# A change to a kernel

A Trainium2 kernel in Tile. Each change is traced through the code before it is run; then its result is given, and at the end why.

## The inputs

From the reference program:

~~~python
D_MODEL = 1024
BATCH = 1
SEQ = 1024
DEPTH = 1
CHUNK = 64
N_MEM = 256
HEAD_DIM = 64
D_MIX = D_MODEL
FOX_HEADS = D_MIX // 2 // HEAD_DIM
CHK_HEADS = D_MIX // 2 // HEAD_DIM
D_FOX = FOX_HEADS * HEAD_DIM
D_CHK = CHK_HEADS * HEAD_DIM
LEFT_CHUNKS = 8
BAND = (LEFT_CHUNKS + 1) * CHUNK
MAX_REL = 128
N_REL = 2 * MAX_REL + 1
Q_BLOCK = 128
MEM_HEADS = 4
MEM_HEAD_DIM = D_MODEL // MEM_HEADS
D_FF = 4 * D_MODEL
EPS = 1e-6
D_IN = 3 * D_FOX + FOX_HEADS + 3 * D_CHK
kernel_name = 'hybrid_fox_chunkrel_memxattn_block'
_drawn_inputs = setup_inputs
def setup_inputs(seed: int = 0) -> dict:
    key = jax.random.key(seed)
    ks = jax.random.split(key, 24)
    f32 = jnp.float32
    def w(k, shape, fan_in):
        return jax.random.normal(k, shape, f32) * fan_in ** -0.5
    def gain(k, n):
        return 1.0 + 0.05 * jax.random.normal(k, (DEPTH, n), f32)
    return {
        'x': jax.random.normal(ks[0], (BATCH, SEQ, D_MODEL), f32),
        'mem': jax.random.normal(ks[1], (BATCH, N_MEM, D_MODEL), f32),
        'w_in': w(ks[2], (DEPTH, D_MODEL, D_IN), D_MODEL),
        'b_fgt': 3.0 + 0.1 * jax.random.normal(ks[3], (DEPTH, FOX_HEADS), f32),
        'rel_bias': 0.2 * jax.random.normal(ks[4], (DEPTH, CHK_HEADS, N_REL), f32),
        'g_fox_out': gain(ks[5], D_FOX),
        'g_chk_out': gain(ks[6], D_CHK),
        'w_out': w(ks[7], (DEPTH, D_MIX, D_MODEL), D_MIX),
        'g_mix_pre': gain(ks[8], D_MODEL),
        'g_mix_post': gain(ks[9], D_MODEL),
        'g_mem_kv': gain(ks[10], D_MODEL),
        'w_mq': w(ks[11], (DEPTH, D_MODEL, D_MODEL), D_MODEL),
        'w_mk': w(ks[12], (DEPTH, D_MODEL, D_MODEL), D_MODEL),
        'w_mv': w(ks[13], (DEPTH, D_MODEL, D_MODEL), D_MODEL),
        'w_mo': w(ks[14], (DEPTH, D_MODEL, D_MODEL), D_MODEL),
        'g_mem_pre': gain(ks[15], D_MODEL),
        'g_mem_post': gain(ks[16], D_MODEL),
        'w_ff1': w(ks[17], (DEPTH, D_MODEL, D_FF), D_MODEL),
        'w_ff2': w(ks[18], (DEPTH, D_FF, D_MODEL), D_FF),
        'g_ff_pre': gain(ks[19], D_MODEL),
        'g_ff_post': gain(ks[20], D_MODEL),
    }
def setup_inputs(seed=0):
    import zlib
    import numpy as np
    out = dict(_drawn_inputs(seed))
    spreads = {}
    factors = {}
    for name, (base, spread) in spreads.items():
        noise = np.random.default_rng([zlib.crc32(name.encode()), seed]).standard_normal(out[name].shape)
        drawn = base * np.exp(spread * noise) if base else spread * noise
        out[name] = __import__('jax').numpy.asarray(drawn.astype(out[name].dtype))
    for name, factor in factors.items():
        out[name] = (out[name] * factor).astype(out[name].dtype)
    return out
~~~

## The kernel

This version passes the check below. Parts that the changes do not touch are left out, as marked.

~~~python
import math
from contextlib import ExitStack
import concourse.bass as bass
import concourse.tile as tile
from concourse import mybir
from concourse.masks import make_identity
F32 = mybir.dt.float32
F32R = mybir.dt.float32r
BF16 = mybir.dt.bfloat16
AF = mybir.ActivationFunctionType
ALU = mybir.AluOpType
PSUM = bass.MemoryType.PSUM
# ... lines 13 to 25 left out
class Tokens:
    def __init__(self, flow, n):
        self.flow, self.free = flow, [0.0] * n
    def ready(self, n=1):
        return len(self.free) >= n and sorted(self.free)[n - 1] <= self.flow.now
# ... lines 31 to 35 left out
class Flow:
    def __init__(self):
        self.now = self.end = 0.0
        self.free = dict.fromkeys(("V", "S", "G", "D"), 0.0)
        self.waiting = {e: [] for e in self.free}
        self.count, self.pumps = 0, []
    def past(self, at):
        return at + 0.2 <= self.now
    def put(self, eng, at, cost, call, then=None, level=0):
        self.count += 1
        self.waiting[eng].append((level, at, self.count, cost, call, then))
    def load(self, at, call, then=None, took=4.5):
        self.put("D", at, 0.55, call, then and (lambda end: then(end + took)))
    def chain(self, at, parts, then=None, level=2):
# ... lines 50 to 54 left out
    def upto(self, t):
# ... lines 56 to 72 left out
        self.now = t
    def run(self, streams, more=lambda: False):
        heads = [[g, next(g, None)] for g in streams]
        idle = 0
        while any(h[1] for h in heads) or more():
            for pump in self.pumps:
                pump()
            for h in heads:
                if h[1] and h[1][1]():
                    cost = h[1][0]
                    self.end = self.now + cost + 0.2
                    h[1] = next(h[0], None)
                    self.upto(self.now + cost)
                    idle = 0
                    break
            else:
                idle += 1
                assert idle < 4000, "no step can be taken"
                self.upto(self.now + 0.05)
        last = self.now
        self.upto(math.inf)
        self.now = last
# ... lines 95 to 99 left out
def build(ctx, tc, nc, out, t):
    def pool(name, bufs=1, space=None, stack=ctx, **kw):
# ... lines 102 to 110 left out
    def mm_tile(shape, name, tag="mm"):
# ... lines 112 to 124 left out
    def mm3(ps, lh, ll, rh, rl, start, stop, more=False):
        nc.tensor.matmul(ps, lh, rh, start=start, stop=False, skip_group_check=more)
        nc.tensor.matmul(ps, lh, rl, start=False, stop=False, skip_group_check=more)
        nc.tensor.matmul(ps, ll, rh, start=False, stop=stop, skip_group_check=more)
# ... lines 129 to 156 left out
    p1 = pool("p1", stack=p1s)
# ... lines 158 to 174 left out
    flow = Flow()
    free = {k: Tokens(flow, n) for k, n in
            dict(s=2, tr=2, pv=2, mm=2, sp=5, p=2, klo=4, bias=2, raw=2, w=2, ot=3, u4=6,
                 q=4, mp=4, pt=1, xt=2, wq=0).items()}
    seen = {}
    def there(*keys):
        return all(flow.past(seen.get(k, math.inf)) for k in keys)
# ... lines 182 to 188 left out
    class Stock:
# ... lines 190 to 262 left out
        def pump(self):
            while self.to_load:
                if isinstance(self.to_load[0], str):
                    n = 3 if self.to_load[0] == "norm" else 2
                    if not free["raw"].ready(n):
# ... lines 268 to 272 left out
                if not free["raw"].ready():
# ... lines 274 to 277 left out
                flow.put("D", flow.now, 0.55, lambda: None, lambda at, k=key: seen.__setitem__(("raw", k), at + 4.2))
            while self.to_split and there(("raw", self.to_split[0])):
# ... lines 280 to 282 left out
                if not free[home].ready(n):
# ... lines 284 to 289 left out
                def halves(at, key=key, eng="V" if vec else "G"):
                    e = nc.vector if eng == "V" else nc.gpsimd
                    last = lambda end: (seen.__setitem__(key, end), free["raw"].give(end))
                    if eng == "V":
# ... lines 294 to 297 left out
                flow.put("S", flow.now, 1.06, lambda key=key: self.hi(key), halves, 2)
    def forget_gates():
        z, e, l, u = [p1.tile([P, TB, 8], F32, tag="fg", bufs=4, name=f"f{n}") for n in "zelu"]
        ea, la, ua = [p1.tile([8, S], F32, tag="klo", bufs=4, name=f"f{n}a") for n in "elu"]
# ... lines 302 to 318 left out
            tr = mm_tile([8, 4, P], f"ftr{g}", "tr")
# ... lines 320 to 332 left out
    class Biases:
        def __init__(self):
            self.left = list(heads)
        def pump(self):
            while self.left and free["bias"].ready():
# ... lines 338 to 355 left out
                if kind == "f":
                    flow.load(flow.now, load, lambda at, n=n, a=a: (mark(("bias", n, a))(at), mask_block(n, a, TB - 1, at)))
                else:
                    flow.load(flow.now, load, lambda at, n=n, a=a: flow.put(
# ... lines 360 to 368 left out
    def score_steps():
        ready = {}
        for n, a in heads:
            for i in range(TB):
                masked[n, a, i] = all_of(("masked", n, a, i), 2, lambda at, key=(n, a, i): ready[key](at))
        for n, a in heads:
            kind, pr = ORDER[n]
            h = pr * 2 + a
            for g in groups(n):
                probs[n, a, g] = {}
                for q in (1, 0) if kind == "f" else (0, 1):
# ... lines 380 to 388 left out
                    for j, (o, w) in enumerate(pieces):
                        wide = max(w, 256)
                        last = j == len(pieces) - 1
                        yield (2 * (wide / 2400 + 0.0135),
                               lambda: there(("qk", n), ("bias", n, a)) and free["s"].ready()
                               and (not fresh or j or free["sp"].ready()))
# ... lines 395 to 408 left out
                        if not last:
                            flow.put("V", flow.end, 0.36 + w / 1250, reduce, free["s"].give)
                        else:
# ... lines 412 to 417 left out
                            rest = [("S", 0.42 + nk / 1040, exp), ("V", 0.17, inv), ("G", 0.25 + nk / 1150, mul)]
# ... lines 419 to 426 left out
                            go = lambda at, w=w, reduce=reduce, after=after: flow.put("V", at, 0.36 + w / 1250, reduce, after)
                            if kind == "f":
                                ready[n, a, i] = go
# ... lines 430 to 449 left out
    def turn_steps():
        for n, a, g in units:
            for c, (kbs, slots, dead) in enumerate(key_steps(n, g)):
                yield (0.109 * (4 - len(dead)),
                       lambda: there(("p", n, a, g, 0), ("p", n, a, g, 1)) and free["tr"].ready() and free["p"].ready())
# ... lines 455 to 459 left out
                tr = mm_tile([P, 4, P], f"ptr{nm}", "tr")
# ... lines 461 to 467 left out
                def split(at, ph=ph, pl=pl, tr=tr, live=live, whole=whole):
# ... lines 469 to 471 left out
                    flow.put("V", at, 0.56 if dead else 0.7, lambda: nc.vector.tensor_sub(pl[:, live, :], tr[:, live, :],
# ... lines 473 to 478 left out
    def value_steps():
        landed = [all_of(("od", k), 32) for k in range(2)]
        for n, a, g in units:
# ... lines 482 to 485 left out
            for c, (kbs, slots, dead) in enumerate(steps):
                yield (0.48, lambda: there(("t", n, a, g, c), ("v", n, 0), ("v", n, 1))
                       and (c or free["pv"].ready() and free["ot"].ready()))
# ... lines 489 to 512 left out
                    free["pv"].give(at)
                    done = all_of(("ot", nm), 2, lambda end: (free["ot"].give(end), landed["fc".index(kind)](end)))
                    for m in range(2):
                        flow.load(at, lambda m=m: nc.sync.dma_start(
                            od[kcol][g // 2][m][a * 64:a * 64 + 64, (g % 2) * 256:(g % 2) * 256 + 256],
                            box["t"][m * 64:m * 64 + 64].rearrange("p a b -> p (a b)")), done, 2.2)
                free["ot"].take()
                flow.put("S", flow.end, 0.4, copy, store)
            leave()
            if g == groups(n)[3] and a == 1:
                for _ in range({1: 4, 3: 4}.get(n, 2 if n > 3 else 0)):
                    free["u4"].give(flow.end)
    def all_of(key, m, then=None):
        count = [m, 0.0]
        def one(at):
            count[0] -= 1
            count[1] = max(count[1], at)
            if count[0] == 0:
                seen[key] = count[1]
                if then:
                    then(count[1])
        return one
    def project_steps(what, n, part, ths=(0, 1)):
        kind, pr = ORDER[n]
        u = 3 if what == "v" else 2
        for th in ths:
            cs = slice(th * HT, (th + 1) * HT)
            for kc in range(KC):
                yield (0.681, lambda: kc or there((what, n)) and free["mm"].ready() and
                       (th or free["u4"].ready(u) and (what != "k" or free["klo"].ready(2))))
                if kc == 0:
                    free["mm"].take()
                    if th == 0:
                        for _ in range(u):
                            free["u4"].take()
                        if what == "k":
                            for _ in range(2):
                                free["klo"].take()
                    ps = mm_tile([P, HT], f"{what}{n}_{th}")
                wh, wl = stock.w[what, n]
                mm3(ps, wh[:, kc, :], wl[:, kc, :], hT[th].hi(kc), hT[th].lo(kc), kc == 0, kc == KC - 1)
            if what == "v":
                if th == 0:
                    vt[n] = u4(f"vt{n}", (P, S), F32)
                    vs2[n] = [u4(f"vs2_{n}{i}", (P, 4, 2, P)) for i in range(2)]
                flow.put("S", flow.end, 0.6, lambda th=th, ps=ps, cs=cs: nc.scalar.activation(vt[n][:, cs], ps, AF.Copy),
                         lambda at, th=th: (free["mm"].give(at), seen.__setitem__(("vt", n, th), at)), 1)
                continue
            if what == "q" and th == 0:
                for a in range(2):
                    qs[n, a] = u4(f"qs{n}{a}", (P, S))
            if what == "k" and th == 0:
                for a in range(2):
                    kd[n, a] = u4(f"kd{n}{a}", (P, S))
                    kl[n, a] = p1.tile([P, S], F32R, tag="klo", bufs=4, name=f"kl{n}{a}")
            both = []
            for a, (own, oth) in enumerate(HALVES):
                def last(at, both=both):
                    both.append(at)
                    if len(both) == 2:
                        free["mm"].give(at)
                if what == "q":
                    pv = ps.rearrange("p (a b) -> p a b", b=P)[:, :, ::1 if kind == "f" else -1]
                    dst = qs[n, a].rearrange("p (a b) -> p a b", b=P)[:, th * 4:th * 4 + 4, :]
                    hi = lambda dst=dst, pv=pv, own=own: nc.scalar.activation(dst[own], pv[own], AF.Copy, scale=-0.125)
                    lo = lambda dst=dst, pv=pv, own=own, oth=oth: nc.vector.scalar_tensor_tensor(
                        dst[oth], pv[own], -0.125, f(dst[own]), op0=ALU.mult, op1=ALU.subtract)
                    flow.put("S", flow.end, 0.6, hi, lambda at, lo=lo, last=last: flow.put(
                        "V", at, 0.7, lo, lambda end: (last(end), part(end)), 1), 1)
                else:
                    d, l = kd[n, a], kl[n, a]
                    hi = lambda d=d, ps=ps, own=own, cs=cs: nc.scalar.activation(d[own, cs], ps[own], AF.Copy)
                    lo = lambda d=d, l=l, ps=ps, own=own, cs=cs: nc.vector.tensor_sub(l[own, cs], ps[own], f(d[own, cs]))
                    copy = lambda x, own=own, oth=oth, cs=cs: nc.sync.dma_start(f(x[oth, cs]), f(x[own, cs]))
                    def then(at, lo=lo, last=last, copy=copy, d=d, l=l):
                        flow.load(at, lambda: copy(d), part, 2.3)
                        flow.put("V", at, 0.7, lo, lambda end: (last(end), flow.load(
                            end, lambda: copy(l), part, 2.3)), 1)
                    flow.put("S", flow.end, 0.6, hi, then, 1)
        if 1 in ths:
# ... lines 593 to 599 stand in the diff
            turn(g)
        def turned(at):
            for _ in range(2):
                free["tr"].give(at)
            flow.chain(at, [("V", 3.2, gate_scan), ("D", 0.55, gate_store)],
                       lambda at: seen.__setitem__("gates", at + 2.0), -1)
        flow.chain(flow.end, [("S", 0.6, lambda: out(0)), ("S", 0.6, lambda: out(1))], turned, -1)
        for n in range(4, 8):
            for th in range(2):
                yield 0.436, lambda: there(("vt", n, th)) and free["tr"].ready()
                free["tr"].take()
                tr = mm_tile([P, 4, P], f"vtr{n}{th}", "tr")
                for b in range(4):
                    nc.tensor.transpose(tr[:, b, :], vt[n][:, th * HT + b * P:th * HT + (b + 1) * P], ident)
                src = tr.rearrange("p b (a d) -> p b a d", d=64)
                dst = vs2[n][th]
                def lo(at, src=src, dst=dst, key=("v", n, th)):
                    flow.put("V", at, 0.7, lambda: nc.vector.tensor_sub(
                        dst[:, :, :, 64:128], src, f(dst[:, :, :, 0:64])),
                        lambda end: (free["tr"].give(end), seen.__setitem__(key, end)), 1)
                flow.put("S", flow.end, 0.6, lambda src=src, dst=dst: nc.scalar.activation(
                    dst[:, :, :, 0:64], src, AF.Copy), lo, 1)
            free["u4"].give(flow.end)
        mT = Act("mT", NM)
        mem_in.append(mT)
        for k in range(0, KC, 2):
            yield 0.436, lambda: there("mem") and free["tr"].ready() and (k or free["u4"].ready(4))
            free["tr"].take()
            if k == 0:
                for _ in range(4):
                    free["u4"].take()
            tr = mm_tile([P, 2, 2, P], f"tr_mem{k}", "tr")
            for j in range(2):
                for q in range(2):
                    nc.tensor.transpose(tr[:, j, q, :], mem_in[q][:, (k + j) * P:(k + j + 1) * P], ident)
            src = tr.rearrange("p a q b -> p a (q b)")
            i, o = k // mT.per, k % mT.per
            dh, dl = mT.h[i][:, o:o + 2, :], mT.l[i][:, o:o + 2, :]
            def lo(at, src=src, dh=dh, dl=dl, k=k):
                flow.put("V", at, 0.7, lambda: nc.vector.tensor_sub(dl, src, f(dh)),
                         lambda end: (free["tr"].give(end), seen.__setitem__(("mT", k), end)), 1)
            flow.put("S", flow.end, 0.6, lambda src=src, dh=dh: nc.scalar.activation(dh, src, AF.Copy), lo, 1)
        for _ in range(2):
            free["raw"].give(flow.end)
    def mem_norm():
        g = raw_tile("g_mem_kv")
        nc.sync.dma_start(g, t["g_mem_kv"].to_broadcast([P, D]))
        for b in range(2):
            xt = raw_tile(f"mem{b}")
            nc.sync.dma_start(xt, t["mem"][b * P:(b + 1) * P, :])
            r, ss = (small.tile([P, 1], F32, tag=k, bufs=8, name=f"{k}_mem{b}") for k in ("rstd", "ss"))
            def square(xt=xt, ss=ss, b=b):
                junk = p1.tile([P, D], BF16, tag="ph", bufs=2, name=f"junkm{b}")
                nc.scalar.activation(junk, xt, AF.Square, scale=1.0 / 32.0, accum_out=ss)
            def root(r=r, ss=ss):
                nc.gpsimd.tensor_scalar(r, ss, EPS, None, op0=ALU.add)
                nc.gpsimd.tensor_tensor(r, r, mhalf[:, 0:1], op=ALU.pow)
            scale = lambda xt=xt, r=r: nc.vector.scalar_tensor_tensor(xt, xt, r, g, op0=ALU.mult, op1=ALU.mult)
            store = lambda xt=xt, b=b: nc.sync.dma_start(md[b], xt)
            flow.chain(flow.now + 6 + b, [("S", 1.1, square), ("G", 0.9, root), ("V", 1.3, scale), ("D", 0.55, store)],
                       lambda at, b=b: [free["raw"].give(at) for _ in range(1 + b)] and seen.__setitem__(("md", b), at))
    mem_in = []
    def mem_loads():
        for b in range(2):
            xt = raw_tile(f"memn{b}")
            nc.sync.dma_start(xt, md[b])
            mem_in.append(xt)
        seen["mem"] = flow.now + 6
    def memory_key_steps(keep):
        for nb in range(KC):
            for kc in range(0, KC, 2):
                yield 0.72, lambda: there(("mT", kc)) and (kc or there(("mk", nb)) and free["mm"].ready()
                                                              and (nb or free["u4"].ready(4)))
                if nb == 0 and kc == 0:
                    for _ in range(4):
                        free["u4"].take()
                    km = Act("km", NM)
                wh, wl = stock.w["mk", nb]
                mT = mem_in[2]
                if kc == 0:
# ... lines 680 to 684 left out
            flow.put("S", flow.end, 0.4, lambda nb=nb, ps=ps: nc.scalar.activation(km.hi(nb), ps, AF.Copy),
                     lambda at, nb=nb, ps=ps: flow.put("V", at, 0.43, lambda: nc.vector.tensor_sub(
                         km.lo(nb), ps, f(km.hi(nb))), free["mm"].give, 1), 1)
        keep.append(km)
    def memory_value_steps(keep):
        mT = mem_in[2]
        vh, vl = [], []
        for nh, bank in enumerate(("mm", "s")):
            cs = slice(nh * HT, (nh + 1) * HT)
            ps = []
            for kp in range(4):
                for m in range(2):
                    yield 1.362, lambda: there(("mv", nh, kp)) and (kp or m or free[bank].ready(2)) \
                        and (vh or free["u4"].ready(4))
                    if not vh:
# ... lines 700 to 703 left out
                        seen["vm"] = flow.now
# ... lines 705 to 712 left out
                    if kp == 3:
                        flow.put("S", flow.end, 0.6, lambda m=m, p=ps[m], cs=cs: nc.scalar.activation(vh[m][:, cs], p, AF.Copy),
                                 lambda at, m=m, p=ps[m], cs=cs, bank=bank: flow.put("V", at, 0.7, lambda: nc.vector.tensor_sub(
# ... lines 716 to 722 left out
    class Outputs:
        def __init__(self):
            self.left = [(th, g) for g in range(2) for th in range(2)]
        def pump(self):
            while self.left:
                th, g = self.left[0]
                if not (there(("od", g)) and ((th, g) == (0, 0) or there("keys")) and free["u4"].ready(12 if (th, g) == (0, 0) else 9)):
# ... lines 730 to 734 left out
        def one(self, th, g):
# ... lines 736 to 740 left out
            eng, add_cost, adder = ("G", 1.45, nc.gpsimd) if g == 0 else ("V", 0.7, nc.vector)
            parts[th, g] = yh, yl, sq
            split = all_of(("y", th, g), 4)
            def summed(at):
# ... lines 745 to 750 left out
                flow.chain(at, [("V", 0.7, call) for call in adds], done, 1)
            squared = all_of(("squares", th, g), 4, summed)
            for i in range(2):
                for j in range(2):
# ... lines 755 to 758 left out
                    def loaded(at, gc=gc, o=o, dh=dh, dl=dl, dst=dst, low=low, last=i == 1 and j == 1):
                        flow.chain(at, [
                            (eng, add_cost, lambda: adder.tensor_add(o, o, low)),
                            ("S", 0.63, lambda: nc.scalar.activation(dh, o, AF.Copy, scale=gc)),
                            ("V", 0.75, lambda: nc.vector.scalar_tensor_tensor(
# ... lines 764 to 767 left out
                    for m, x in enumerate((o, low)):
                        flow.load(flow.now, lambda x=x, kc=kc, m=m: nc.sync.dma_start(x, od[kc][th][m]), here, 3.0)
    outputs = Outputs()
    def rstd_steps(g, ths=(0, 1)):
        for th in ths:
            yield 0.5, lambda: there(("sq", th, g)) and free["pv"].ready()
# ... lines 774 to 785 left out
            flow.put("V", flow.end, 0.16, add, root)
# ... lines 787 to 802 left out
    class Rows:
        def __init__(self):
            self.left = [("w", n) for n in range(TB)] + [("m", n) for n in range(4)]
        def pump(self):
            while self.left and free["xt"].ready():
# ... lines 808 to 815 left out
                flow.load(flow.now, load, mark(("xt", nm, n)))
    def close_row(nm, n, at, dst, gnext, then):
# ... lines 818 to 825 left out
        def store(end):
            flow.load(end, lambda: nc.sync.dma_start(dst[n], xin[nm, n]), mark(("x1d", n)) if nm == "w" else None, 3)
            rest = [("S", 1.1, lambda: square_sum(xin[nm, n], s2)),
                    ("G", 0.95, lambda: root(1, s2)),
                    ("V", 1.3, lambda: nc.vector.scalar_tensor_tensor(y, xin[nm, n], r[1], gains[gnext],
                                                                      op0=ALU.mult, op1=ALU.mult))]
            flow.chain(end, rest, lambda t_: (free["xt"].give(t_), then(t_)), 1)
        def wait(end):
            if ("xt", nm, n) in seen:
                flow.put("V", max(end, seen["xt", nm, n]), 1.3, add, store, 1)
# ... lines 836 to 839 left out
    class Back:
        def __init__(self):
            self.left = [0, 1]
        def pump(self):
            while self.left and there(("yd", self.left[0])) and free["u4"].ready(6) and (
# ... lines 845 to 848 left out
                for b in range(4):
                    flow.load(flow.now, lambda b=b, th=th: nc.sync.dma_start(ys["w", th][0][b], yd[th * 4 + b]), done)
    def y_half(name):
        return p1.tile([P, HT], F32R, tag="klo", bufs=4, name=name)
    def mix_steps(g):
        for th, nh in ((0, 0), (0, 1), (1, 0), (1, 1)):
            cs = slice(nh * HT, (nh + 1) * HT)
            for b in range(4):
                c = slice(b * P, (b + 1) * P)
                for k in range(4):
                    yield (0.681, lambda: k % 2 or there(("wo", g, nh, k // 2)) and (k or
                           there(("y", th, g), ("rs", th, g)) and free["mm"].ready()
                           and (free["klo"].ready() if g == 0 else there(("yb", th)))))
# ... lines 862 to 877 left out
                else:
# ... lines 879 to 882 left out
                    def rest(at, yc=yc, ssc=ssc, cs=cs, n=th * 4 + b, nh=nh):
                        free["mm"].give(at)
                        parts_ = [("S", 0.65, lambda: square_sum(yc, ssc, HT)),
                                  ("V", 0.7, lambda: nc.vector.tensor_tensor(yc, yc, gains["mix"][:, cs], op=ALU.mult))]
                        flow.chain(at, parts_, (lambda end: close_row("w", n, end, x1d, "mem", mixed(n))) if nh else None, 1)
                    flow.put("V", flow.end, 0.7, out, rest)
# ... lines 889 to 901 left out
    def row_steps(nm, th, dst, name):
        for a in (0, 2):
            for k in range(0, KC, 2):
                yield (0.436, lambda: there(*((dst, th * 4 + a + q) for q in range(2))) and (free["tr"].ready() or free["pv"].ready())
                       and ((dst, th) in acts or free["u4"].ready(8)))
                bk = "tr" if free["tr"].ready() else "pv"
# ... lines 908 to 921 left out
                def lo(at, src=src, dh=dh, dl=dl, key=(dst, "T", th, a, k), bk=bk):
                    flow.put("V", at, 0.7, lambda: nc.vector.tensor_sub(dl, src, f(dh)),
# ... lines 924 to 928 left out
    def query_steps(th):
        for h in range(4):
            for nb in range(2):
                for kc in range(KC):
                    yield (0.681, lambda: (kc or there(("mq", th, h, nb)) and free["mm"].ready() and free["q"].ready())
# ... lines 934 to 945 left out
                flow.put("S", flow.end, 0.6, lambda a=a, ps=ps: nc.scalar.activation(a, ps, AF.Copy, scale=0.0625),
                         lambda at, a=a, b=b, ps=ps, key=("qm", th, h, nb): flow.put(
                             "V", at, 0.7, lambda: nc.vector.scalar_tensor_tensor(
# ... lines 949 to 952 left out
    def memory_score_steps():
        for th in range(2):
            for h in range(4):
                for b in range(4):
                    yield (0.72, lambda: there(("qm", th, h, 0), ("qm", th, h, 1)) and free["s"].ready()
                           and free["mp"].ready())
# ... lines 959 to 974 left out
                    flow.chain(flow.end, [("V", 0.43, top), ("S", 0.5, exp)],
                               lambda at, inv=inv, mul=mul, key=("pm", th, h, b): (
                                   free["s"].give(at),
                                   flow.chain(at, [("V", 0.17, inv), ("G", 0.5, mul)], mark(key), 0)), 0)
                for _ in range(2):
                    free["q"].give(flow.end)
    def memory_turn_steps():
        for th in range(2):
            for h in range(4):
                for b2 in range(2):
                    yield 0.436, lambda: there(*(("pm", th, h, b2 * 2 + j) for j in range(2))) \
                        and free["tr"].ready() and (b2 or free["pt"].ready())
# ... lines 987 to 990 left out
                    tr = mm_tile([P, 2, 2, P], f"mtr{th}{h}{b2}", "tr")
# ... lines 992 to 996 left out
                    flow.put("S", flow.end, 0.6, lambda dh=dh, tr=tr: nc.scalar.activation(dh, tr, AF.Copy),
                             lambda at, dh=dh, dl=dl, tr=tr, key=("pt", th, h, b2): flow.put(
                                 "V", at, 0.7, lambda: nc.vector.tensor_sub(dl, tr, f(dh)),
                                 lambda end: (free["tr"].give(end), seen.__setitem__(key, end))))
    def memory_out_steps():
        for th in range(2):
            for h in range(4):
                done = all_of(("o", th, h), 2)
                for nb in range(2):
                    yield 1.362, lambda: there(("pt", th, h, 0), ("pt", th, h, 1)) and free["pv"].ready() \
                        and (nb or free["u4"].ready(2))
# ... lines 1008 to 1018 left out
                    flow.put("S", flow.end, 0.6, lambda oh=oh, ps=ps: nc.scalar.activation(oh, ps, AF.Copy),
                             lambda at, oh=oh, ol=ol, ps=ps, done=done: flow.put(
                                 "V", at, 0.7, lambda: nc.vector.tensor_sub(ol, ps, f(oh)),
# ... lines 1022 to 1025 left out
    def product_steps(th, nhs):
        for nh in nhs:
# ... lines 1028 to 1030 left out
            for kp, b in first + [(kp, b) for kp in (2, 3) for b in range(4)]:
                tag = "mm" if b < 2 else "s"
                yield (1.362, lambda: there(("mo", th, nh, kp), ("o", th, kp)) and (kp or free[tag].ready()
                       and (("m", th) in ys or free["u4"].ready(4))))
# ... lines 1035 to 1046 left out
                if kp == 3:
# ... lines 1048 to 1055 left out
                    flow.put("V", flow.end, 0.7, lambda y=y, p=ps[b], cs=cs: nc.vector.tensor_tensor(
# ... lines 1057 to 1061 left out
    def second_filler():
        yield from mix_steps(1)
        yield from query_steps(0)
        yield from product_steps(0, (0, 1))
        yield from query_steps(1)
        yield from product_steps(1, (0,))
    def second_rows():
        yield from row_steps("w", 0, "h2", "h2T")
        yield from row_steps("w", 1, "h2", "h2T")
        yield from row_steps("m", 0, "h3", "h3T")
    def filler_steps(keep):
        for n in range(8):
            part = all_of(("qk", n), 12)
            for ths in ((0,), (1,)) if n == 0 else ((0, 1),):
                yield from project_steps("q", n, part, ths)
                if n > 3:
                    yield from project_steps("v", n, part)
                yield from project_steps("k", n, part, ths)
# ... lines 1080 to 1082 left out
        yield from memory_key_steps(keep)
        seen["keys"] = flow.end
        yield from mix_steps(0)
        yield from memory_value_steps(keep)
# ... lines 1087 to 1098 left out
    with tc.manual_schedule():
# ... lines 1100 to 1103 left out
        def load_xt(th, kp, cut=False):
            tag, n = (("klo", 4), ("sp", 5))[th]
            xf[th][kp] = p1.tile([P, 2, HT], F32, tag=tag, bufs=n, name=f"xf{th}{kp}")
            for c in (slice(0, 1), slice(1, 2)) if cut else (slice(0, 2),):
                yield nc.sync.dma_start(xf[th][kp][:, c, :], t["x_t"][th, kp][:, c, :])
        def load_wv(g, i, cut=False):
# ... lines 1110 to 1113 left out
            for c in (slice(0, 1), slice(1, b - a)) if cut else (slice(0, b - a),):
                yield nc.sync.dma_start(r[:, c, :], t[f"w_v{g}"][:, a + c.start:a + c.stop, :])
# ... lines 1116 to 1165 left out
            d = p1.tile([P, 4, P], F32, tag="ph", bufs=2, name=f"diag{th}")
            for b in range(4):
                nc.vector.tensor_scalar(d[:, b, :], ident, r[:, b:b + 1], 1.0, op0=ALU.mult, op1=ALU.mult)
            return d
        def spread(th, d, tag):
            ps = mm_tile([P, HT], f"rt{th}", tag)
            nc.tensor.matmul(ps, ones, d.rearrange("p a b -> p (a b)"), start=True, stop=True)
            r = p1.tile([P, HT], F32, tag="pl", bufs=2, name=f"rt{th}")
            nc.scalar.activation(r, ps, AF.Copy)
            rt.append(r)
        def norm(th, kc):
            x = xf[th][kc // 2][:, kc % 2, :]
            nc.vector.scalar_tensor_tensor(x, x, gp[:, kc:kc + 1], rt[th], op0=ALU.mult, op1=ALU.mult)
        def norm_split(th, kc):
            x = xf[th][kc // 2][:, kc % 2, :]
            h, l = hT[th].hi(kc), hT[th].lo(kc)
            nc.scalar.activation(h, x, AF.Copy)
            nc.vector.tensor_sub(l, x, f(h))
        def value_banks(g, th):
            tags = (("mm", "s"), ("tr", "pv"))[g]
            n = 264 if g == 0 else 256
            return [mm_tile([P, n], f"v{g}{th}{b}", tags[b // 2]) for b in range(4)]
        def value_part(banks, th, w, kcs):
            for kc in kcs:
                for b in range(4):
                    c = slice(b * P, (b + 1) * P)
                    mm3(banks[b], hT[th].hi(kc, c), hT[th].lo(kc, c), *w[kc], kc == 0, kc == KC - 1)
        def values_out(g, th, banks):
            for b in range(4):
                kb = th * 4 + b
                r = rall[:, kb:kb + 1]
                src = banks[b][:, 0:256].rearrange("p (h d) -> p h d", d=64)
                dh = vs[g][kb // 2][:, kb % 2, :, 0:64]
                nc.scalar.activation(dh, src, AF.Copy, scale=r)
                if g == 0:
                    nc.scalar.activation(fcol[:, kb, :], banks[b][:, 256:264], AF.Copy, scale=r)
                nc.vector.scalar_tensor_tensor(vs[g][kb // 2][:, kb % 2, :, 64:128], src, r, f(dh),
                                               op0=ALU.mult, op1=ALU.subtract)
        w0, rest = wv_split(0, 0, nc.vector, True)
        plain_split(0, 0)
        rest()
        for kc in range(1, 3):
            plain_split(0, kc)
        w0 += wv_split(0, 1, nc.vector)
        for kc in range(3, 6):
            plain_split(0, kc)
        w0 += wv_split(0, 2, nc.vector)
        for kc in range(6, 8):
            plain_split(0, kc)
        V = value_banks(0, 0)
        value_part(V, 0, w0, range(KC))
        w1 = wv_split(1, 0, nc.gpsimd)
        w1 += wv_split(1, 1, nc.gpsimd)
        for b in range(4):
            square(b)
        for b in range(4, 8):
            load_row(b)
        nc.sync.dma_start(bfgt, t["b_fgt"].to_broadcast([P, 8]))
        nc.sync.dma_start(gcol, t["g_heads"])
        stock.load(3)
        W = value_banks(1, 0)
        value_part(W, 0, w1, range(5))
        d = root(0)
        values_out(0, 0, V)
        spread(0, d, "s")
        value_part(W, 0, w1, range(5, 8))
        for kc in range(4):
            plain_split(1, kc)
        V = value_banks(0, 1)
        value_part(V, 1, w0, range(4))
        for kc in range(4, 8):
            plain_split(1, kc)
        value_part(V, 1, w0, range(4, 5))
        for b in range(4, 6):
            square(b)
        for kc in range(2):
            norm(0, kc)
        values_out(1, 0, W)
        for b in range(6, 8):
            square(b)
# ... lines 1246 to 1253 stand in the diff
            norm_split(0, kc)
        W = value_banks(1, 1)
        value_part(W, 1, w1, range(KC))
        gparts, gate_turn, gate_scan, gate_store = forget_gates()
        values_out(0, 1, V)
        for call in gparts[:4]:
            call()
        stock.split_now(2)
        for kc in range(3):
            norm(1, kc)
        for call in gparts[4:6]:
            call()
        for kc in range(3, 6):
            norm(1, kc)
        for call in gparts[6:8]:
            call()
        for kc in range(6, KC):
            norm(1, kc)
        for kc in range(2):
            norm_split(1, kc)
        for call in gparts[8:]:
            call()
        for kc in range(2, KC):
            norm_split(1, kc)
        values_out(1, 1, W)
        bias_rows(0)
        bias_rows(1)
        flow.put("D", 14.0, 0.55, lambda: nc.sync.dma_start(rd, rows[0]))
        flow.free.update(V=5.0, S=3.0)
        km, vmh, vml = attention_phase()
    p1s.close()
    p2s = ExitStack()
    p2 = pool("p2", stack=p2s)
    p2xs = ExitStack()
    p2x = pool("p2x", stack=p2xs)
    with tc.manual_schedule():
        free["wq"].give(flow.now)
        for key, src in (("mix", "g_mix_post"), ("mem", "g_mem_pre")):
            gains[key] = gain(p2, t[src], src)
        flow.pumps[1] = Rows().pump
        flow.run([memory_out_steps(), memory_turn_steps(), memory_score_steps(), rstd_steps(1, (1,)), second_rows(),
                  second_filler()], lambda: stock.to_load or stock.to_split)
    p2xs.close()
    gmpost, gffpre = gains["memo"], gains["ff"]
    o = [outs[1, h] for h in range(4)]
    y, ss = ys["m", 1]
    h3 = [acts["h3", 0]]
    NP = FF // (2 * P)
    AHEAD = 7
    gd = [[dr.tile([P, 2, HT], F32, name=f"gd{i}_{k}") for k in range(NP // 2)] for i in range(7)]
    p1d = [dr.tile([P, 2, HT], F32, name=f"p1d{j}") for j in range(AHEAD)]
    prs = ExitStack()
    pr = pool("pr", stack=prs, side="right")
    region = [True]
    def t2(name):
        if region[0]:
            return pr.tile([P, HT], F32, tag="t2", bufs=9, name=name)
        return pf.tile([P, HT], F32, tag="t2", bufs=11, name=name)
    banks = [0]
    def bank(name, tag=None):
        if tag is None:
            tag = ("mm", "s", "tr", "pv")[banks[0] % 4]
            banks[0] += 1
        return mm_tile([P, HT], name, tag)
    class Block:
        def __init__(self, name, tiles=None):
            self.h, self.l = tiles or ([u4(f"{name}_hi{i}", (P, 2, HT)) for i in range(2)],
                                       [u4(f"{name}_lo{i}", (P, 2, HT)) for i in range(2)])
        def at(self, kc):
            return self.h[kc // 2][:, kc % 2, :], self.l[kc // 2][:, kc % 2, :]
    B11 = Block("B11", (h3[0].h[0:2], h3[0].l[0:2]))
    B21 = Block("B21", (h3[0].h[2:4], h3[0].l[2:4]))
    def raw_w(src, name):
        raw = wp.tile([P, D], F32, tag="wraw", bufs=3, name=name)
        nc.sync.dma_start(raw, src)
        return raw
    class HiLo:
        def __init__(self, raw, n, p, tag, bufs, name):
            self.raw = raw
            self.hi = p.tile([P, n], F32R, tag=f"{tag}hi", bufs=bufs, name=f"{tag}hi_{name}")
# ... lines 1334 to 1342 left out
    def product(ps, w, off, blk, more=False):
# ... lines 1344 to 1359 left out
        p1 = t2(f"p1_{j}")
# ... lines 1361 to 1372 left out
        _, p1, g11, add = first_row(j, was.pop(j), ("mm", "s"))
# ... lines 1374 to 1396 left out
                tr = mm_tile([P, 2, 2, P], f"trx{a}{kp}", ("tr", "pv")[self.i])
# ... lines 1398 to 1454 left out
        ps = mm_tile([P, HT], f"ym11{b}", "tr" if b < 2 else "pv")
# ... lines 1456 to 1843 left out
~~~

## The check

Each version is built for the chip and then run in the instruction-level simulator with its race detector on. The run must end, and the outputs must be finite and agree with the reference within bounds. A version can fail by a data race, a semaphore race, a deadlock, NaN or inf, wrong values, a read of memory that it has not written, or a refusal by the build. The simulator fills memory that was never written with NaN and refuses most reads of bytes that still belong to an earlier tile. Tile gives a tile its slot at its first write; tiles of one tag take their slots in the order in which the code first writes them, while other ready work may be reordered; a deadlock over slots is found when the kernel is built. The race detector takes semaphore waits and drains, with what follows from them, as order. Queue order serves between TensorE's matmuls and transposes, except in the row-tile case below; on another engine it does not order a compute instruction's write after an earlier compute instruction's read, whatever the distance. It also counts as data races, when nothing orders them, two engines on one PSUM bank and 32-partition quadrant, reads included; two matmuls from different row tiles of one tiling mode into one bank and quadrant; and two Pool instructions in which different Q7 cores both read or both write the same 16 partitions, the cores being counted from each operand's start partition. A wait on an engine's compute instruction covers its earlier compute instructions. Most reads of SBUF or PSUM bytes last written under another tensor's name are refused, padding included.

## Change 1, to the kernel above

~~~diff
--- before.py
+++ after.py
@@ -593,7 +593,7 @@
             stock.done((what, n))
     vt = {}
     def side_steps():
-        yield 0.87, lambda: flow.now > 5.0 and free["tr"].ready(2)
+        yield 0.87, lambda: flow.now > 11.0 and free["tr"].ready(2)
         turn, out = gate_turn
         for g in range(2):
             free["tr"].take()
@@ -1246,8 +1246,8 @@
         for kc in range(2, 6):
             norm(0, kc)
         d = root(1)
+        value_part(V, 1, w0, range(5, 8))
         spread(1, d, "pv")
-        value_part(V, 1, w0, range(5, 8))
         for kc in range(6, KC):
             norm(0, kc)
         for kc in range(KC):
~~~

### Trace

1. Hunk by hunk.
   - Hunk 1, `side_steps`: the first step's host-side condition moves from `flow.now > 5.0` to `flow.now > 11.0`. It covers two `tr` banks, the gate turns, `out(0)`, `out(1)`, `gate_scan` and `gate_store`, hence the `fg` and `klo` tiles of `forget_gates`.
   - Hunk 2: `value_part(V, 1, w0, range(5, 8))` now precedes `spread(1, d, "pv")`. It touches the V banks (tags `mm`, `s`), one `pv` bank, the diagonal (`ph`) and `rt` (`pl`).

2. Hunk 2. Could the moved matmuls disturb an open accumulation? `V = value_banks(0, 1)` holds two `mm` and two `s` banks. kc 0 to 4 are already emitted, kc 0 carries `start`, and kc 5, 6, 7 follow with `stop` at 7. The spread matmul writes a different tile, in a `pv` bank. Two live tiles never share a bank, so its `start` clears no bit of V; the Trainium skill's PSUM page limits that clear to the written bank and quadrants.

3. Does `spread(1)` get its bank? The earlier `pv` holders are W's banks 2 and 3, last read by `values_out(1, 0, W)`, which is emitted before both lines. `d = root(1)` is still written before the spread reads it. `norm_split(0, kc)`, which overwrites hT[0], comes after; V reads hT[1], and hT[1]'s `norm_split(1, kc)` is later still. `values_out(0, 1, V)` still follows all eight kc. This hunk closes.

4. Hunk 1: which slots do the delayed gate tiles need? `ea, la, ua = [p1.tile([8, S], F32, tag="klo", bufs=4, ...)]`: three tiles of a four-slot tag. The same tag carries `kl[n, a] = p1.tile([P, S], F32R, tag="klo", bufs=4, ...)`. The token count is `klo=4`, all free at time 0, and the printed part of `side_steps` takes no `klo` token. So the tokens allow k work while three gate tiles are still to come; only time kept them apart.

5. Old timing. `filler_steps` for n = 0 runs `q` th 0, `k` th 0, then `q` and `k` th 1, if stock is ready from the start. `q` th 0 is 8 x 0.681 = 5.45. The side step fires near 5.45 and costs 0.87; `out` takes 1.2 on S, and `gate_scan` is emitted on V near 8. `k` th 0 ends near 11.8, so kl00 and kl01 are first written after that. Order: gate tiles, then kl00 in the fourth slot and kl01 in a slot left by a gate tile whose readers are already emitted. That works.

6. New timing. `q` th 0 ends near 5.65 and `k` th 0 near 11.1, just over 11.0. No step of `q` th 1 goes first: the side step follows, to about 11.97. For `k` th 0, `hi` goes on S from about 11.3, two at 0.6, and `lo` on V at about 11.95 and 12.65. `lo` is `nc.vector.tensor_sub(l[own, cs], ...)`, the first write of kl00 and kl01. The outs go on S from about 12.5, and `gate_scan` reaches V no earlier than about 13.85. So both kl tiles take slots before the scan.

7. Count: kl00, kl01, ea, la, ua are five tiles on four slots. The writes inside `forget_gates` are left out; the [8, S] shape and the [8, 4, P] turn say that all three follow the turn. The fifth, written at the latest in `gate_scan`, must wait for a release. The gate tiles are read until the scan or the store itself, so the candidate is kl00 or kl01.

8. Can kl00 be released first? It still needs its th 1 half, written by a `lo` on V put after the scan, and then every score block of head (0, 0). Those blocks need `("qk", 0)`, and their `reduce` calls on V free the two `s` banks. `with tc.manual_schedule():` keeps VectorE's instructions in the order in which the code issues them, so those instructions stand behind `gate_scan`. The scan waits for kl00's release, and that release waits for instructions behind the scan: a cycle.

9. Could the host model prevent it? The `k` step only asks `free["klo"].ready(2)`, true with four tokens. The assertion `idle < 4000` is not met, since the model knows nothing of the gates' slots. Two things could avoid the cycle: `stock` making `("k", 0)` late, or V being backlogged past 13.85 so that the level -1 scan overtakes the level 1 `lo`. The stock timing lines are partly left out; `stock.load(3)` and `stock.split_now(2)` point to early readiness.

10. Weighing. Hunk 2 is a harmless reorder. Hunk 1 very likely puts kl00 and kl01 ahead of the gate scan in a four-slot tag and closes a slot cycle through VectorE's queue, which the build would find before any value is computed. The remaining doubt is the hidden stock timing and gate writes. Forecast: deadlock.

Verdict before the run: it deadlocks (chance of passing: 27 in 100).

### Result

The version deadlocked.

~~~text
DeadlockException: Deadlock detected!
Tile fla_773 (needed by I-963, InstTensorScalarPtr from kernel.py::327) is waiting for a slot of tag 'klo' of pool 'p1' (bufs=4); all of that tag's slots are held by fea_772, fua_774, kl00_929, kl01_931.
Tile q1_0_1010 (needed by I-1011, InstMatmult from kernel.py::126) is waiting for a slot of tag 'mm' of pool 'ps' (bufs=2); all of that tag's slots are held by k0_1_981, q0_1_946.
If the tiles on a line above must be live at the same time, raise bufs= for their tag or give some of them another tag.
  line 1840, in kernel: with tile.TileContext(nc, schedule_with_timeline_sim=True) as tc:
~~~

## Trying a fix

Steps 6 to 8 found this fault: tile fla_773 is the fifth tile, needed by I-963 at line 327, while fea_772, fua_774, kl00_929 and kl01_931 hold klo's four slots. The mm line, q1_0_1010 behind q0_1_946 and k0_1_981, likely follows from that stall.

~~~diff
--- before.py
+++ after.py
@@ -540,5 +540,5 @@
             for kc in range(KC):
                 yield (0.681, lambda: kc or there((what, n)) and free["mm"].ready() and
-                       (th or free["u4"].ready(u) and (what != "k" or free["klo"].ready(2))))
+                       (th or free["u4"].ready(u) and (what != "k" or there("gates") and free["klo"].ready(2))))
                 if kc == 0:
                     free["mm"].take()
~~~

The first k projection now waits for the mark that follows gate_store, so the scan and the store are emitted before kl00 is written, and the fifth klo tile waits only for work already emitted. The 11.0 threshold and the moved value_part stay. The idle count stays far below 4000, and the gate chain needs no k work. The remaining risk is that the later start of head 0 shifts the hidden streams into an order that meets another slot limit. Chance of passing: 80 in 100.

The patched version passed the check.

The run confirms that the first `k` projection may wait for `there("gates")` with both hunks kept; the patched version was not run on a chip. The patch cures the fault for the check. It orders more than the scan needs: that projection, and `q` th 1 behind it, wait for the mark set after `gate_store` too. Line 327 and the bodies of `gate_scan` and `gate_store` are left out, so which call first writes `fla` and which calls last read the gate tiles are inferred from the message and the order of the chain. Tokens still do not count the gates' three `klo` tiles. No run tested hunk 2 alone.

## Why change 1 failed

The deciding rule is in part stated with the check and borne out by the message: a slot is taken at a tile's first write and kept until release, so where `tc.manual_schedule()` fixes an engine's order, a release queued behind the write that waits for it never comes.

In the passing kernel `flow.now > 5.0` protected these lines: it issued the gate scan ahead of the first `kl` writes. That was timing alone; no slot was reserved.

On a chip. The build stops while the instructions are being ordered, so no program exists and nothing reaches a chip.

The trace in hindsight. The forecast was right, and steps 6 to 8 decided it. Step 7 rested on left-out lines for "all three follow the turn" and for where the fifth tile is first written; the message shows that `fla` is the one without a slot, while `fea` and `fua` already hold theirs. Step 9's doubts, late stock or a backlogged V, are settled: neither put the scan first. The `mm` wait of `q1_0` was not traced.

To carry over. When a change moves the host-model time of a step whose tiles share a tag with other work, count the tiles of that tag whose first writes now come before the moved step's last one, and check whether any release needs an instruction queued behind it. Check too whether the tokens count those tiles at all.
